# A change to a kernel

A Trainium2 kernel in Tile for eight cores. Each change is traced through the code before it is run; then its result is given, and at the end why.

## The reference

~~~python
import math
import jax, jax.numpy as jnp
from jax import lax
import numpy as np
D_MODEL = 1024
BATCH = 1
SEQ = 1024
DEPTH = 1
D_CONV = D_MODEL
CONV_WIDTH = 3
N_HEADS = 16
HEAD_DIM = 64
D_ATTN = N_HEADS * HEAD_DIM
ATTN_PATTERNS = ((128, 1), (512, 4), (2048, 16))
QB = 128
IN_COLS = 4 * D_CONV + 4 * D_ATTN + 2 * D_MODEL
EPS = 1e-6
kernel_name = "hybrid_gated_shortconv_dilated_alibi_attn"
def rms_norm(x, g):
    xf = x.astype(jnp.float32)
    y = xf * lax.rsqrt(jnp.mean(xf * xf, axis=-1, keepdims=True) + EPS)
    return (y * g.astype(jnp.float32)).astype(x.dtype)
def alibi_slopes(n_heads):
    return jnp.exp2(-8.0 * jnp.arange(1, n_heads + 1, dtype=jnp.float32) / n_heads)
def causal_depthwise_conv(u, w):
    return lax.conv_general_dilated(
        u, w.astype(u.dtype)[:, None, :], window_strides=(1,),
        padding=[(CONV_WIDTH - 1, 0)],
        dimension_numbers=("NWC", "WIO", "NWC"),
        feature_group_count=u.shape[-1])
def dilated_window_attention(q, k, v, window, dilation, slopes):
    B, S, H, Dh = q.shape
    d = dilation
    win = window // dilation
    assert win == QB
    L = S // d
    nb = -(-L // QB)
    Lp = nb * QB
    def to_sub(t):
        t = t.reshape(B, L, d, H, Dh)
        return jnp.pad(t, ((0, 0), (0, Lp - L), (0, 0), (0, 0), (0, 0)))
    qs = (to_sub(q) * (Dh ** -0.5)).reshape(B, nb, QB, d, H, Dh)
    def key_blocks(t):
        tp = jnp.pad(to_sub(t), ((0, 0), (QB, 0), (0, 0), (0, 0), (0, 0)))
        prev = tp[:, :Lp].reshape(B, nb, QB, d, H, Dh)
        cur = tp[:, QB:QB + Lp].reshape(B, nb, QB, d, H, Dh)
        return jnp.concatenate([prev, cur], axis=2)
    kb = key_blocks(k)
    vb = key_blocks(v)
    s = jnp.einsum("bnqrhe,bnkrhe->bnrhqk", qs, kb,
                   preferred_element_type=jnp.float32)
    q_loc = jnp.arange(QB)[:, None] + QB
    k_loc = jnp.arange(2 * QB)[None, :]
    delta = q_loc - k_loc
    key_sub = jnp.arange(nb)[:, None] * QB - QB + jnp.arange(2 * QB)[None, :]
    valid = ((delta >= 0) & (delta <= win))[None] & (key_sub >= 0)[:, None, :]
    bias = -slopes[:, None, None] * (d * delta).astype(jnp.float32)[None]
    s = jnp.where(valid[None, :, None, None], s + bias, -jnp.inf)
    m = jnp.max(s, axis=-1, keepdims=True)
    p = jnp.exp(s - m)
    den = jnp.sum(p, axis=-1)
    lse = m[..., 0] + jnp.log(den)
    o = jnp.einsum("bnrhqk,bnkrhe->bnqrhe", p, vb.astype(jnp.float32))
    o = o / jnp.transpose(den, (0, 1, 4, 2, 3))[..., None]
    o = o.reshape(B, Lp, d, H, Dh)[:, :L].reshape(B, S, H, Dh)
    lse = jnp.transpose(lse, (0, 1, 4, 2, 3)).reshape(B, Lp, d, H)[:, :L].reshape(B, S, H)
    return o, lse
def mixture_of_dilations(q, k, v, slopes):
    outs, lses = [], []
    for window, dilation in ATTN_PATTERNS:
        o, lse = dilated_window_attention(q, k, v, window, dilation, slopes)
        outs.append(o)
        lses.append(lse)
    alpha = jax.nn.softmax(jnp.stack(lses, axis=0), axis=0)
    o = jnp.sum(alpha[..., None] * jnp.stack(outs, axis=0), axis=0)
    return o.astype(q.dtype)
def hybrid_mixer(h, w_in, b_merge, conv_w, w_out_conv, w_out_attn, w_o):
    B, S, _ = h.shape
    proj = jnp.einsum("bsd,dc->bsc", h, w_in)
    splits = np.cumsum([D_CONV] * 4 + [D_ATTN] * 4 + [D_MODEL])
    xc, bg, cg, zc, q, k, v, za, g_conv, g_attn = jnp.split(proj, splits, axis=-1)
    c = causal_depthwise_conv(cg * xc, conv_w)
    y_conv = jnp.einsum("bsc,cd->bsd", jax.nn.silu(zc) * bg * c, w_out_conv)
    shp = (B, S, N_HEADS, HEAD_DIM)
    o = mixture_of_dilations(q.reshape(shp), k.reshape(shp), v.reshape(shp),
                             alibi_slopes(N_HEADS)).reshape(B, S, D_ATTN)
    y_attn = jnp.einsum("bsc,cd->bsd", jax.nn.silu(za) * o, w_out_attn)
    g_conv = jax.nn.sigmoid(g_conv + b_merge[:D_MODEL])
    g_attn = jax.nn.sigmoid(g_attn + b_merge[D_MODEL:])
    merged = g_conv * y_conv + g_attn * y_attn
    return jnp.einsum("bsd,de->bse", merged, w_o)
def setup_float32(seed: int = 0) -> dict:
    key = jax.random.key(0)
    ks = jax.random.split(key, 10)
    f32 = jnp.float32
    x = jax.random.normal(ks[0], (BATCH, SEQ, D_MODEL), f32)
    norm_g = 1.0 + 0.02 * jax.random.normal(ks[1], (DEPTH, D_MODEL), f32)
    w_in = jax.random.normal(ks[2], (DEPTH, D_MODEL, IN_COLS), f32) * D_MODEL ** -0.5
    b_merge = 0.01 * jax.random.normal(ks[3], (DEPTH, 2 * D_MODEL), f32)
    conv_w = jax.random.normal(ks[4], (DEPTH, CONV_WIDTH, D_CONV), f32) * CONV_WIDTH ** -0.5
    w_out_conv = jax.random.normal(ks[5], (DEPTH, D_CONV, D_MODEL), f32) * D_CONV ** -0.5
    w_out_attn = jax.random.normal(ks[6], (DEPTH, D_ATTN, D_MODEL), f32) * D_ATTN ** -0.5
    w_o = jax.random.normal(ks[7], (DEPTH, D_MODEL, D_MODEL), f32) * D_MODEL ** -0.5
    final_g = 1.0 + 0.02 * jax.random.normal(ks[8], (D_MODEL,), f32)
    return {"x": x, "norm_g": norm_g, "w_in": w_in, "b_merge": b_merge,
            "conv_w": conv_w, "w_out_conv": w_out_conv, "w_out_attn": w_out_attn,
            "w_o": w_o, "final_g": final_g}
def reference_float32(x, norm_g, w_in, b_merge, conv_w, w_out_conv, w_out_attn, w_o, final_g):
    h = x
    for layer in range(DEPTH):
        u = rms_norm(h, norm_g[layer])
        h = h + hybrid_mixer(u, w_in[layer], b_merge[layer], conv_w[layer],
                             w_out_conv[layer], w_out_attn[layer], w_o[layer])
    return rms_norm(h, final_g)
_drawn_inputs = setup_float32
def setup_float32(seed=0):
    import zlib
    import numpy as np
    out = dict(_drawn_inputs(seed))
    spreads = {}
    factors = {'norm_g': 3.994, 'b_merge': 29.547, 'final_g': 8.952}
    for name, (base, spread) in spreads.items():
        noise = np.random.default_rng([zlib.crc32(name.encode()), seed]).standard_normal(out[name].shape)
        drawn = base * np.exp(spread * noise) if base else spread * noise
        out[name] = __import__('jax').numpy.asarray(drawn.astype(out[name].dtype))
    for name, factor in factors.items():
        out[name] = (out[name] * factor).astype(out[name].dtype)
    return out
def setup_inputs():
    return {k: jnp.asarray(v).astype(jnp.bfloat16) for k, v in setup_float32(0).items()}
def reference(**inputs):
    out = reference_float32(**{k: v.astype(jnp.float32) for k, v in inputs.items()})
    return jax.tree.map(lambda v: v.astype(jnp.bfloat16), out)
~~~

## The kernel

This version passes the check below.

~~~python
import numpy as np
import concourse.bass as bass
from concourse import mybir
from concourse.masks import make_identity
from concourse.libnrt import PhysicalAddress
from concourse.replica_groups import get_dma_mask_from_physical
AF = mybir.ActivationFunctionType
ALU = mybir.AluOpType
BF = mybir.dt.bfloat16
F32 = mybir.dt.float32
F32R = mybir.dt.float32r
G8 = [list(range(8))]
EPS = 1e-6
NEG = -1.0e30
AGROUPS = (((0, 4), (4, 8)), ((0, 8),))
BGROUPS = (((1, 4), (4, 8)), ((1, 4), (4, 8)))
PIECES = tuple((k, k + 1) for k in range(8))
PSEM = (0, 1, 2, 3, 4, 5, 6, 12)
ALL = ("core_a", "core_b", "hbm")
ORDER = (3, 2, 1, 0, 7, 6, 5, 4)
ARRIVE = {6: 13.7, 7: 16.7, 2: 18.1, 0: 19.6, 3: 21.2, 1: 22.7, 8: 24.2, 9: 25.7}
LAT = 0.13
DBG = 0
XA = 656
RSAT = 2
UPOOL = (7,)
STEPS = (((0, 2), (2, 4), (4, 6), (6, 8)), ((0, 2), (2, 4), (4, 5), (5, 6), (6, 8)))
QKAT = 13.7
TWO = ("mm", "lg0", "lg1", "p0", "p1", "pts0", "pts1", "th3")
class Op:
    pass
class Sched:
    def __init__(self, slots):
        self.ops, self.free = [], {r: [0.0] * n for r, n in slots.items()}
        self.now = None
    def op(self, eng, dur, fn, deps=(), at=0.0, prio=0.0, acq=(), rel=()):
        o = Op()
        o.eng, o.dur, o.fn, o.at, o.prio, o.acq, o.rel = eng, dur, fn, at, prio, acq, list(rel)
        o.deps = [d for d in deps if d is not None]
        o.n, o.end = len(self.ops), None
        self.ops.append(o)
        return o
    def hold(self, slot, o):
        self.free[slot][0] = None
        o.slot = {slot: 0}
        o.taker = {slot: o}
        o.rel.append(slot)
    def link(self):
        taken = set()
        for o in self.ops:
            o.slot = getattr(o, "slot", {})
            o.taker = getattr(o, "taker", {})
            for r in o.rel:
                seen, wave = set(), [o]
                while r not in o.taker:
                    wave = [d for w in wave for d in w.deps if d not in seen]
                    seen.update(wave)
                    for d in wave:
                        if r in d.acq and (r, d.n) not in taken:
                            taken.add((r, d.n))
                            o.taker[r] = d
                            break
    def next(self, r):
        return min(((t, i) for i, t in enumerate(self.free[r]) if t is not None), default=None)
    def buf(self, r):
        return f"{r}_{self.now.slot[r]}"
    def emit(self, clock):
        self.link()
        todo = list(self.ops)
        while todo:
            best = None
            for eng, now in clock.items():
                ready = []
                for o in todo:
                    if o.eng != eng or any(d.end is None for d in o.deps) or any(self.next(r) is None for r in o.acq):
                        continue
                    t = max([o.at] + [d.end + (LAT if d.eng != eng else 0.0) for d in o.deps])
                    t = max([t] + [self.next(r)[0] + LAT for r in o.acq])
                    ready.append((t, o))
                if not ready:
                    continue
                first = min(t for t, _ in ready)
                start = max(first, now if eng != "NET" else 0.0)
                _, _, t, o = min((o.prio, o.n, t, o) for t, o in ready if t <= start + 1e-9)
                start = max(t, start)
                if best is None or (start, o.n) < best[:2]:
                    best = (start, o.n, o)
            start, _, o = best
            for r in o.acq:
                o.slot[r] = self.next(r)[1]
                self.free[r][o.slot[r]] = None
            o.end = start + o.dur
            if o.eng != "NET":
                clock[o.eng] = o.end
            for r in o.rel:
                self.free[r][o.taker[r].slot[r]] = o.end
            todo.remove(o)
            if DBG: print("%8.3f %7.3f %s %s" % (start, o.dur, o.eng, o.prio))
            self.now = o
            if o.fn is not None:
                o.fn()
        return clock
def input_shard_spec():
    return {"conv_w": (None, None, ALL), "x": (None, ALL, None)}
def _tables():
    q = np.arange(128)[:, None]
    j = np.arange(1024)[None, :]
    delta = q + 896 - j
    c = np.zeros(delta.shape, np.int64)
    for window, d in ((128, 1), (512, 4), (2048, 16)):
        c += (delta >= 0) & (delta % d == 0) & (delta <= window)
    logc = np.where(c > 0, np.log(np.maximum(c, 1).astype(np.float64)), NEG).astype(np.float32)
    slopes = np.exp2(-8.0 * np.arange(1, 17) / 16).astype(np.float32)
    sl = np.zeros((128, 16), np.float32)
    sl[:, :] = -slopes[None, :]
    pair = (np.arange(128)[:, None] % 32 == np.arange(128)[None, :] % 32).astype(np.float32)
    return logc, sl, pair
def kernel(tc, ins, outs):
    nc = tc.nc
    logc_np, sl_np, pair_np = _tables()
    logc_d = nc.inline_tensor(logc_np)
    sl_d = nc.inline_tensor(sl_np)
    pair_d = nc.inline_tensor(pair_np)
    x, w_in = ins["x"][0], ins["w_in"][0]
    out = outs[0][0]
    with (
        tc.sbuf_pool(name="const", bufs=1) as cp,
        tc.sbuf_pool(name="work", bufs=2) as wp2,
        tc.sbuf_pool(name="slots", bufs=1) as wp,
        tc.psum_pool(name="ps", bufs=1) as ps,
    ):
        ub = cp.tile([128, 8192], BF, name="ub")
        uh = [
            ub[:, a * 1024 : b * 1024].rearrange("p (r k s) -> p r k s", r=8, k=b - a) for a, b in PIECES
        ]
        rsrow = cp.tile([1, 8, 128], F32R, name="rsrow")
        rb = [cp.tile([128, 8, 64], BF, name=f"rb{i}") for i in range(2)]
        ra = [cp.tile([128, 8, 64], BF, name=f"ra{i}") for i in range(2)]
        rg = [[cp.tile([128, 8, 64], BF, name=f"rg{i}{t}") for t in range(2)] for i in range(2)]
        od = nc.dram_tensor("o_all", [2, 2, 8, 32, 1024], BF)[:, :, :, :, :]
        xd = nc.dram_tensor("x_all", [1024, 1024], BF)[:, :]
        with tc.collective(
            replica_groups=G8,
            shared_outs=[*uh] + [t[:] for t in (rsrow, *rb, *ra, *rg[0], *rg[1])] + [xd, od],
            sems=13,
        ) as cc:
            with tc.manual_schedule():
                _body(tc, nc, cc, cp, wp, wp2, ps, ins, x, w_in, out, pair_d, sl_d, logc_d, ub, uh, rsrow, rb, ra, rg, xd, od)
def _body(tc, nc, cc, cp, wp, wp2, ps, ins, x, w_in, out, pair_d, sl_d, logc_d, ub, uh, rsrow, rb, ra, rg, xd, od):
    xo = cp.tile([128, 1024], BF, name="xo")
    nc.sync.dma_start(out=xo[:, 0:XA], in_=x[:, 0:XA])
    grow = cp.tile([8, 128], BF, name="grow")
    nc.scalar.dma_start(out=grow[:], in_=ins["norm_g"][0].rearrange("(k p) -> k p", k=8))
    nc.scalar.dma_start(out=xo[:, XA:1024], in_=x[:, XA:1024])
    warm = cp.tile([128, 512], BF, name="warm")
    nc.vector.memset(warm[:], 0.0)
    mhalf = cp.tile([128, 1], F32, name="mhalf")
    nc.vector.memset(mhalf[:], -0.5)
    epst = cp.tile([128, 1], F32, name="epst")
    nc.vector.memset(epst[:], EPS)
    tiny = cp.tile([128, 1], F32, name="tiny")
    nc.scalar.activation(tiny[:], mhalf[:], AF.Sqrt, scale=-1.0)
    idn = cp.tile([128, 128], BF, name="idn")
    make_identity(nc, idn[:])
    idn_r = cp.tile([128, 128], F32R, name="idn_r")
    nc.gpsimd.tensor_copy(idn_r[:], idn[:])
    ones = cp.tile([1, 128], F32, name="ones")
    nc.vector.memset(ones[:], 1.0)
    ones_r = cp.tile([1, 128], F32R, name="ones_r")
    nc.vector.tensor_copy(ones_r[:], ones[:])
    pid = nc.sync.partition_id()
    wvz = cp.tile([128, 8, 256], BF, name="wvz")
    wst = {g: cp.tile([128, 8, 128], BF, name=f"w{g}")[:] for g in (0, 1, 2, 3, 4, 5, 8, 9)}
    wst[6] = wvz[:, :, 0:128]
    wst[7] = wvz[:, :, 128:256]
    def load_w(g, k0=0, k1=8):
        return nc.sync.dma_start(
            out=wst[g][:, k0:k1, :],
            in_=w_in[k0 * 128 : k1 * 128, bass.ds(pid * 128 + g * 1024, 128)].rearrange("(k p) c -> p k c", p=128),
        )
    load_w(4, 0, 3)
    load_w(5, 0, 3)
    xr = cp.tile([128, 1024], BF, name="xr")
    nc.gpsimd.memset(xr[0:64, :], 0.0)
    xq = [cp.tile([128, 256], BF, name=f"xq{c}") for c in range(2)]
    pair = cp.tile([128, 128], F32, name="pair")
    wps = ps.tile([128, 512], F32, name="mm_0")
    def warm_up(*widths):
        for w in widths:
            nc.tensor.matmul(wps[:, 0:w], warm[:, 0:128], warm[:, 0:w], start=True, stop=True)
    ss = cp.tile([128, 2], F32, name="ss")
    rt = cp.tile([128, 1], F32, name="rt")
    rs = cp.tile([128, 1], F32R, name="rs")
    rs_row = cp.tile([1, 128], F32R, name="rs_row")
    junk = wp.tile([128, 1024], BF, name="junk", tag="p0_0")
    warm_up(512, 512, 512, 512)
    gps = ps.tile([128, 8], BF, name="o")
    nc.tensor.transpose(gps[:], grow[:], idn[0:8, 0:8])
    gf = cp.tile([128, 8], F32, name="gf")
    nc.vector.tensor_copy(gf[:], gps[:])
    nc.scalar.activation(junk[:, 0:XA], xo[:, 0:XA], AF.Square, scale=1.0 / 32, accum_out=ss[:, 0:1])
    tps = [
        ps.tile([128, k1 - k0, 128], BF, name=t) for (k0, k1), t in zip(PIECES[:5], ("pt", "s0", "s1", "o", "mm_1"))
    ]
    uss = [cp.tile([128, k1 - k0, 128], BF, name=f"us{j}") for j, (k0, k1) in enumerate(PIECES)]
    def turn(j, *widths):
        for k in range(*PIECES[j]):
            nc.tensor.transpose(tps[j][:, k - PIECES[j][0], :], xo[:, k * 128 : (k + 1) * 128], idn[:])
        warm_up(*widths)
    def evict(j, act):
        for k in range(*PIECES[j]):
            o, i, g = uss[j][:, k - PIECES[j][0], :], tps[j][:, k - PIECES[j][0], :], gf[:, k : k + 1]
            if act:
                nc.scalar.activation(o, i, AF.Copy, scale=g)
            else:
                nc.vector.tensor_scalar(o, i, g, None, ALU.mult)
    unmet = {}
    def sent(sem, inc, dst, last=True):
        total, dsts = unmet.pop(sem, (0, []))
        total, dsts = total + inc, [*dsts, dst]
        if last:
            cc.wait_inc(cc.sems[sem], total, acquire=dsts)
        else:
            unmet[sem] = total, dsts
    def send(j):
        inc = cc.remote_dma_broadcast_einops(
            uh[j], uss[j][:], remote_sem=cc.sems[PSEM[j]], repeat="R p k s -> S p R k s"
        )
        sent(PSEM[j], inc, uh[j])
    def more_w(k0, k1):
        for g in (4, 5):
            nc.gpsimd.memset(wst[g][:, k0 : k0 + 1, 0:2], 0.0)
            load_w(g, k0, k1)
    turn(0, 256)
    evict(0, False)
    send(0)
    turn(1, 256)
    evict(1, False)
    send(1)
    more_w(3, 6)
    nc.vector.tensor_tensor_reduce(
        junk[:, XA:1024], xo[:, XA:1024], xo[:, XA:1024], 1.0 / 1024, EPS, ALU.mult, ALU.add, ss[:, 1:2]
    )
    turn(2, 256)
    turn(3, 256)
    turn(4, 256)
    evict(3, True)
    evict(2, False)
    send(2)
    nc.scalar.activation(rt[:], ss[:, 0:1], AF.Sqrt, bias=ss[:, 1:2])
    with nc.allow_low_precision(reason="the rows' scales are rounded once, to 12 bits"):
        nc.vector.reciprocal(rs[:], rt[:])
    rest = ps.tile([128, 3, 128], BF, name="pt")
    tps.extend(rest[:, j : j + 1, :] for j in range(3))
    turn(5)
    turn(6)
    turn(7, 256)
    evict(5, True)
    evict(4, False)
    evict(6, True)
    evict(7, True)
    rp = ps.tile([1, 128], F32, name="o")
    nc.tensor.matmul(rp[:], rs[:], idn_r[:], start=True, stop=True)
    nc.vector.tensor_copy(rs_row[:], rp[:])
    inc = cc.remote_dma_broadcast_einops(rsrow[:], rs_row[:], remote_sem=cc.sems[7], repeat="R p f -> S p R f")
    cc.wait_inc(cc.sems[7], inc, acquire=[rsrow[:]])
    send(3)
    send(4)
    more_w(6, 8)
    send(5)
    send(6)
    send(7)
    nc.gpsimd.memset(wvz[:, 0:1, 0:2], 0.0)
    load_w(6, 0, 4)
    load_w(6, 4, 8)
    nsl = cp.tile([128, 2], F32, name="nsl")
    nc.sync.dma_start(out=nsl[:], in_=sl_d[:, bass.ds(pid * 2, 2)])
    logc = cp.tile([128, 1024], F32, name="logc")
    nc.gpsimd.memset(logc[:, 0:2], 0.0)
    nc.sync.dma_start(out=logc[:], in_=logc_d[:, :])
    load_w(7)
    load_w(2)
    load_w(0)
    cw = cp.tile([128, 3], BF, name="cw")
    nc.sync.dma_start(out=cw[:], in_=ins["conv_w"][0].rearrange("t p -> p t"))
    load_w(3)
    load_w(1)
    bm = cp.tile([128, 2], BF, name="bm")
    for t in range(2):
        nc.sync.dma_start(
            out=bm[:, t : t + 1],
            in_=ins["b_merge"][0][bass.ds(pid * 128 + t * 1024, 128)].rearrange("(p o) -> p o", o=1),
        )
    load_w(8)
    load_w(9)
    wo = []
    for n in ("w_out_attn", "w_out_conv"):
        t = cp.tile([128, 8, 1024], BF, name=n)
        nc.sync.dma_start(out=t[:], in_=ins[n][0].rearrange("(k p) e -> p k e", p=128))
        wo.append(t)
    woa, woc = wo
    wof = ub[:].rearrange("p (k e) -> p k e", k=8)
    fg = cp.tile([128, 256], BF, name="fg")
    for q in range(4):
        nc.sync.dma_start(
            out=fg[q * 32 : (q + 1) * 32, :],
            in_=ins["final_g"][q * 256 : (q + 1) * 256].unsqueeze(0).broadcast_to((32, 256)),
        )
    nc.sync.dma_start(out=pair[:], in_=pair_d[:, :])
    pair_r = cp.tile([128, 128], F32R, name="pair_r")
    pid2 = nc.partition_id([mybir.EngineType.SP, mybir.EngineType.Activation, mybir.EngineType.Pool])
    delta = wp.tile([128, 1024], F32, name="lg0_0")
    nc.gpsimd.iota(delta[:], [[-1, 1024]], base=896, channel_multiplier=1, allow_small_or_imprecise_dtypes=True)
    def of_k(tiles, k):
        j = next(j for j, (a, b) in enumerate(PIECES) if a <= k < b)
        return tiles[j][:, :, k - PIECES[j][0], :]
    un = [cp.tile([128, 8, b - a, 128], BF, name=f"un{i}") for i, (a, b) in enumerate(PIECES)]
    def ut(k, r0, r1):
        return of_k(un, k)[:, r0:r1, :]
    sc = Sched({t: 2 if t in TWO else 1 for t in ("s0", "s1", "pt", "o", *TWO)})
    op = sc.op
    def psum(tag, shape, dt=F32):
        return ps.tile(shape, dt, name=sc.buf(tag) if tag in TWO else tag)
    qT = cp.tile([128, 1024], BF, name="qT")
    kT = cp.tile([128, 1024], BF, name="kT")
    pq = ps.tile([128, 1024], F32, name="s0")
    pk = ps.tile([128, 1024], F32, name="s1")
    rsf = wp.tile([128, 1024], F32, name="rsf", tag="lg1_0")
    rsh = wp.tile([128, 8, 128], BF, name="rsh", tag="p1_0")
    def spread_scales():
        rps = []
        for hf in range(2):
            rps.append(ps.tile([128, 4, 128], F32, name=f"mm_{hf}"))
            nc.tensor.matmul(rps[hf][:], ones_r[:], rsrow[:, hf * 4 : hf * 4 + 4, :], start=True, stop=True)
        for hf in range(2):
            (nc.scalar.copy, nc.vector.tensor_copy)[hf](rsh[:, hf * 4 : hf * 4 + 4, :], rps[hf][:])
        for hf in range(2):
            nc.scalar.copy(rsf[:, hf * 512 : hf * 512 + 512], rps[hf][:].rearrange("p r s -> p (r s)"))
    for i, (k0, k1) in enumerate(PIECES):
        for p, g in ((pq, 4), (pk, 5)):
            for hf in range(2):
                for k in range(k0, k1):
                    nc.tensor.matmul(
                        p[:, hf * 512 : (hf + 1) * 512],
                        wst[g][:, k, :],
                        of_k(uh, k)[:, hf * 4 : hf * 4 + 4, :],
                        start=k == 0,
                        stop=k == 7,
                    )
        if i == RSAT:
            spread_scales()
    for k in range(8):
        (nc.gpsimd if k in UPOOL else nc.vector).tensor_tensor(of_k(un, k), of_k(uh, k), rsh[:], ALU.mult)
    def qk_evict(hf):
        hc = slice(hf * 512, (hf + 1) * 512)
        return (
            op("DVE", 0.6, lambda: nc.vector.tensor_tensor(kT[:, hc], pk[:, hc], rsf[:, hc], ALU.mult), at=QKAT),
            op(
                "DVE",
                0.6,
                lambda: nc.vector.scalar_tensor_tensor(qT[:, hc], pq[:, hc], 0.125, rsf[:, hc], ALU.mult, ALU.mult),
                at=QKAT,
            ),
        )
    ev0, ev1 = qk_evict(0), qk_evict(1)
    sc.hold("s0", ev1[1])
    sc.hold("s1", ev1[0])
    vb = cp.tile([128, 8, 128], BF, name="vb")
    sz = cp.tile([128, 8, 128], BF, name="sz")
    expset = op("ACT", 1.3, None, deps=[ev0[1], ev1[1]])
    def seq_unit(w, i0, at, prio):
        box = []
        def part(j):
            if j == 0:
                box.append(psum("mm", [128, 4, 128]))
            for k in range(8):
                nc.tensor.matmul(
                    box[0][:, j, :],
                    ut(k, i0 + j, i0 + j + 1).rearrange("p r s -> p (r s)"),
                    w[:, k, :],
                    start=k == 0,
                    stop=k == 7,
                )
        last = None
        for j in range(4):
            last = op("PE", 0.526, lambda j=j: part(j), deps=[last], at=at, prio=prio, acq=["mm"] if j == 0 else [])
        return last, box
    def unit(g, hf, prio):
        box = []
        def part(k0):
            if k0 == 0:
                box.append(psum("mm", [128, 512]))
            for k in range(k0, k0 + 2):
                nc.tensor.matmul(
                    box[0][:], wst[g][:, k, :], ut(k, hf * 4, hf * 4 + 4), start=k == 0, stop=k == 7
                )
        last = None
        for k0 in range(0, 8, 2):
            last = op(
                "PE", 0.526, lambda k0=k0: part(k0), deps=[last], at=ARRIVE[g], prio=prio, acq=["mm"] if k0 == 0 else []
            )
        return last, box
    v_done = {}
    sz_done = {}
    def v_unit(i0):
        pe, box = seq_unit(wst[6], i0, ARRIVE[6], 1)
        v_done[i0] = op("DVE", 0.6, lambda: nc.vector.tensor_copy(vb[:, i0 : i0 + 4, :], box[0][:]), deps=[pe], rel=["mm"], prio=1)
    def za_unit(i0, prio):
        pe, box = seq_unit(wst[7], i0, ARRIVE[7], prio)
        th = []
        def tanh():
            th.append(wp.tile([128, 4, 128], BF, name="th", tag=sc.buf("th3")))
            nc.scalar.activation(th[0][:], box[0][:], AF.Tanh, scale=0.5)
        t = op("ACT", 0.48, tanh, deps=[pe, expset], prio=prio, acq=["th3"])
        sz_done[i0] = op(
            "DVE",
            0.6,
            lambda: nc.vector.scalar_tensor_tensor(sz[:, i0 : i0 + 4, :], th[0][:], 1.0, box[0][:], ALU.add, ALU.mult),
            deps=[t],
            rel=["mm", "th3"],
            prio=prio,
        )
    v_unit(0)
    v_unit(4)
    za_unit(0, 3)
    za_unit(4, 30)
    bias = [None, None]
    def make_bias(h):
        bias[h] = cp.tile([128, 1024], F32, name=f"bias{h}")
        nc.vector.scalar_tensor_tensor(bias[h][:], delta[:], nsl[:, h : h + 1], logc[:], ALU.mult, ALU.add)
    b_done = [op("DVE", 1.2, lambda h=h: make_bias(h), at=15.2, prio=2) for h in range(2)]
    u = cp.tile([128, 1026], BF, name="u")
    nc.gpsimd.memset(u[:, 0:2], 0.0)
    cwf = cp.tile([128, 3], F32, name="cwf")
    cw_done = op("DVE", 0.07, lambda: nc.vector.tensor_copy(cwf[:], cw[:]), at=21.0, prio=29)
    bmh = cp.tile([128, 2], F32, name="bmh")
    bm_done = op("DVE", 0.07, lambda: nc.vector.tensor_scalar(bmh[:], bm[:], 0.5, None, ALU.mult), at=25.0, prio=29)
    recv = {}
    u_done = []
    def conv(hf, prio):
        b0 = hf * 512
        cgs, cv, th2, szc = [], [], [], []
        def e_cg():
            cgs.append(wp2.tile([128, 512], BF, name="cgs"))
            nc.scalar.copy(cgs[0][:], bcg[0][:])
        def e_xc():
            nc.vector.tensor_tensor(u[:, 2 + b0 : 514 + b0], bxc[0][:], cgs[0][:], ALU.mult)
        def tap0():
            cv.append(wp2.tile([128, 512], F32, name="cv"))
            nc.gpsimd.tensor_scalar(cv[0][:], u[:, b0 : b0 + 512], cwf[:, 0:1], None, ALU.mult)
        def tap(t):
            nc.vector.scalar_tensor_tensor(
                cv[0][:], u[:, b0 + t : b0 + t + 512], cwf[:, t : t + 1], cv[0][:], ALU.mult, ALU.add
            )
        def e_th():
            th2.append(wp2.tile([128, 512], F32, name="th2"))
            nc.scalar.activation(th2[0][:], bzc[0][:], AF.Tanh, scale=0.5)
        def e_zc():
            szc.append(wp2.tile([128, 512], F32, name="szc"))
            nc.vector.scalar_tensor_tensor(szc[0][:], th2[0][:], 1.0, bzc[0][:], ALU.add, ALU.mult)
        sa = cp.tile([128, 512], BF, name=f"sa{hf}")
        def e_bg():
            nc.vector.scalar_tensor_tensor(szc[0][:], szc[0][:], 0.5, bbg[0][:], ALU.mult, ALU.mult)
        def e_sa():
            nc.vector.tensor_tensor(sa[:], szc[0][:], cv[0][:], ALU.mult)
        def send():
            inc = cc.remote_dma_broadcast_einops(
                ra[hf][:], sa[:], remote_sem=cc.sems[9 + hf], rearrange="R p (S s) -> S p R s"
            )
            sent(9 + hf, inc, ra[hf][:], False)
        pcg, bcg = unit(2, hf, prio)
        o1 = op("ACT", 0.48, e_cg, deps=[pcg, expset], rel=["mm"], prio=prio)
        pxc, bxc = unit(0, hf, prio)
        o2 = op("DVE", 0.6, e_xc, deps=[pxc, o1, *u_done], rel=["mm"], prio=prio)
        u_done.append(o2)
        o3 = op("POOL", 1.6, tap0, deps=[o2, cw_done], prio=prio)
        o4 = op("DVE", 0.66, lambda: tap(1), deps=[o3], prio=prio + 1)
        o5 = op("DVE", 0.66, lambda: tap(2), deps=[o4], prio=prio + 1)
        pzc, bzc = unit(3, hf, prio)
        o6 = op("ACT", 0.48, e_th, deps=[pzc, expset], prio=prio)
        o7 = op("DVE", 0.6, e_zc, deps=[o6], rel=["mm"], prio=prio)
        pbg, bbg = unit(1, hf, prio)
        o8 = op("DVE", 0.6, e_bg, deps=[pbg, o7], rel=["mm"], prio=prio)
        o9 = op("DVE", 0.6, e_sa, deps=[o8, o5], prio=prio)
        o10 = op("POOL", 0.2, send, deps=[o9], prio=prio)
        sent_c.append(o10)
    sent_c = []
    tanhs = []
    def gates(hf, prios):
        done = []
        for t in (1, 0):
            prio = prios[t]
            sg = cp.tile([128, 512], BF, name=f"sg{hf}{t}")
            pe, box = unit(8 + t, hf, prio)
            th3 = []
            def tanh(t=t, th3=th3, box=box):
                th3.append(wp.tile([128, 512], BF, name="th3", tag=sc.buf("th3")))
                nc.scalar.activation(th3[0][:], box[0][:], AF.Tanh, bias=bmh[:, t : t + 1], scale=0.5)
            def fin(sg=sg, th3=th3):
                nc.vector.tensor_scalar(sg[:], th3[0][:], 0.5, 0.5, ALU.mult, ALU.add)
            def send(t=t, sg=sg):
                sem = 11 if hf and t == 0 else 9 + hf
                inc = cc.remote_dma_broadcast_einops(
                    rg[hf][t][:], sg[:], remote_sem=cc.sems[sem], rearrange="R p (S s) -> S p R s"
                )
                sent(sem, inc, rg[hf][t][:], t == 0 or hf == 1)
                if hf == t == 0:
                    load_x()
            o1 = op("ACT", 0.6, tanh, deps=[pe, expset, bm_done], rel=["mm"], acq=["th3"], prio=prio)
            tanhs.append(o1)
            o2 = op("DVE", 0.25, fin, deps=[o1], rel=["th3"], prio=prio)
            done.append(op("POOL", 0.2, send, deps=[o2, *done, sent_b[hf], sent_c[hf], None if hf else sent_x], prio=prio))
        for k, o in ((("g", hf, 0), done[1]), (("g", hf, 1), done[1 - hf]), (("a", hf), done[1 - hf])):
            recv[k] = op("NET", 3.0, None, deps=[o])
        if hf:
            recv["b", 1] = op("NET", 3.0, None, deps=[done[0]])
        else:
            recv["x"] = op("NET", 6.0, None, deps=[done[1]])
        return done
    ogT = cp.tile([128, 8, 128], BF, name="ogT")
    ogs = {0: [], 1: []}
    qz = [cp.tile([128, 256], BF, name=f"qz{h}") for h in range(2)]
    for h in range(2):
        nc.gpsimd.memset(qz[h][64 - h * 64 : 128 - h * 64, :], 0.0)
    def make_qz():
        for h in range(2):
            hs = slice(h * 64, (h + 1) * 64)
            nc.gpsimd.tensor_copy(qz[h][hs, :], qT[hs, 0:256])
    qz_done = op("POOL", 1.0, make_qz, deps=[ev0[1]], prio=1)
    shared = {}
    def attend(qb, prio):
        n = (qb + 1) * 128
        off = 512 if qb == 2 else 0
        i0 = qb // 4 * 4
        s, p, pts = [None, None], [None, None], [None, None]
        st = {}
        def qk():
            for c0 in range(0, n, 512):
                for h in range(2):
                    hs = slice(h * 64, (h + 1) * 64)
                    if c0 == 0:
                        s[h] = psum(f"s{h}", [128, 1024])
                    c1 = min(c0 + 512, n)
                    if qb < 2:
                        nc.tensor.matmul(s[h][:, :n], qz[h][:, qb * 128 : n], kT[:, :n], start=True, stop=True)
                    else:
                        nc.tensor.matmul(s[h][:, c0:c1], qT[hs, qb * 128 : n], kT[hs, c0:c1], start=True, stop=True)
            if qb == 3:
                for h in range(2):
                    hs = slice(h * 64, (h + 1) * 64)
                    nc.tensor.matmul(s[h][:, 512:896], qT[hs, 256:384], kT[hs, 0:384], start=True, stop=True)
        def mx(h):
            st["lg", h] = wp.tile([128, 1024], F32, name=f"lg{h}", tag=sc.buf(f"lg{h}"))
            st["m", h] = cp.tile([128, 1], F32, name=f"m{h}_{qb}")
            nc.vector.tensor_tensor_reduce(
                st["lg", h][:, :n],
                s[h][:, off : off + n],
                bias[h][:, 896 - qb * 128 : 1024],
                -1.0,
                3.0e38,
                ALU.add,
                ALU.min,
                st["m", h][:],
            )
        def ex(h):
            p[h] = wp.tile([128, 1024], BF, name=f"p{h}", tag=sc.buf(f"p{h}"))
            st["den", h] = cp.tile([128, 1], F32, name=f"den{h}_{qb}")
            nc.scalar.activation(
                p[h][:, :n], st["lg", h][:, :n], AF.Exp, bias=st["m", h][:], scale=-1.0, accum_out=st["den", h][:]
            )
        def rd(h):
            st["rden", h] = cp.tile([128, 1], F32, name=f"rden{h}_{qb}")
            nc.vector.reciprocal(st["rden", h][:], st["den", h][:])
        def tr(h):
            st["pt", h] = psum("pt", [128, 1024], BF)
            for kb in range(qb + 1):
                ks = slice(kb * 128, (kb + 1) * 128)
                nc.tensor.transpose(st["pt", h][:, ks], p[h][:, ks], idn[:])
        def cpy(h):
            pts[h] = wp.tile([128, 1024], BF, name=f"pts{h}", tag=sc.buf(f"pts{h}"))
            (nc.vector.tensor_copy, nc.scalar.copy)[h](pts[h][:, :n], st["pt", h][:, :n])
        def pv(h):
            if h == 0:
                st["o"] = psum("o", [128, 128])
            hs = slice(h * 64, (h + 1) * 64)
            for kb in range(qb + 1):
                ks = slice(kb * 128, (kb + 1) * 128)
                nc.tensor.matmul(st["o"][:, hs], pts[h][:, ks], vb[:, kb, hs], start=kb == 0, stop=kb == qb)
        def scale(h):
            if h == 0:
                st["og"] = cp.tile([128, 128], BF, name=f"og_{qb}")
            hs = slice(h * 64, (h + 1) * 64)
            nc.vector.scalar_tensor_tensor(
                st["og"][:, hs], st["o"][:, hs], st["rden", h][:], sz[:, qb, hs], ALU.mult, ALU.mult
            )
        def out_t():
            st["ot"] = psum("o", [128, 128], BF)
            nc.tensor.transpose(st["ot"][:], st["og"][:], idn[:])
        def out_c():
            nc.scalar.activation(ogT[:, qb, :], st["ot"][:], AF.Copy, scale=0.5)
        k = n / 1024
        if qb == 2:
            s, o_qk, before = shared["s"]
        else:
            d = 1.052 * k if qb < 2 else 0.22 + 0.526 * k + (0.2 if qb == 3 else 0.0)
            o_qk = op("PE", d, qk, deps=[*ev0, *ev1, qz_done if qb < 2 else None], prio=prio, acq=["s0", "s1"])
            before = [None, None]
        o_ex, o_rd, o_pv = [], [], []
        o_mx = [
            op("DVE", 0.07 + 1.07 * k, lambda h=h: mx(h), deps=[o_qk, b_done[h], before[h]], prio=prio, rel=[f"s{h}"] if qb != 3 else [], acq=[f"lg{h}"])
            for h in range(2)
        ]
        if qb == 3:
            shared["s"] = (s, o_qk, o_mx)
        o_cp = []
        for h in range(2):
            o_ex.append(op("ACT", 0.28 + 0.85 * k, lambda h=h: ex(h), deps=[o_mx[h], expset], prio=prio, acq=[f"p{h}"], rel=[f"lg{h}"]))
            o_rd.append(op("DVE", 0.08, lambda h=h: rd(h), deps=[o_ex[h]], prio=prio))
            o_tr = op("PE", 0.526 * k, lambda h=h: tr(h), deps=[o_ex[h]], prio=prio, acq=["pt"], rel=[f"p{h}"])
            o_cp.append(
                op(
                    ("DVE", "ACT")[h],
                    (0.07 + 0.53 * k, 0.06 + 0.85 * k)[h],
                    lambda h=h: cpy(h),
                    deps=[o_tr],
                    prio=prio,
                    rel=["pt"],
                    acq=[f"pts{h}"],
                )
            )
        for h in range(2):
            o_pv.append(
                op(
                    "PE",
                    0.01 + 0.265 * k,
                    lambda h=h: pv(h),
                    deps=[o_cp[h], v_done[0], v_done[i0], *o_pv],
                    prio=prio,
                    acq=["o"] if h == 0 else [],
                    rel=[f"pts{h}"],
                )
            )
        o_sc = []
        for h in range(2):
            o_sc.append(
                op(
                    "DVE",
                    0.2,
                    lambda h=h: scale(h),
                    deps=[o_rd[h], o_pv[1], sz_done[i0], *o_sc],
                    prio=prio,
                    rel=["o"] if h == 1 else [],
                )
            )
        o_t = op("PE", 0.066, out_t, deps=o_sc, prio=prio - 0.5, acq=["o"])
        ogs[qb // 4].append(op("ACT", 0.16, out_c, deps=[o_t], prio=prio - 0.5, rel=["o"]))
    for i, qb in enumerate(ORDER):
        attend(qb, 4 + i)
    def send_attn(hf):
        inc = cc.remote_dma_broadcast_einops(
            rb[hf][:],
            ogT[:, hf * 4 : hf * 4 + 4, :].rearrange("p a b -> p (a b)"),
            remote_sem=cc.sems[(8, 10)[hf]],
            rearrange="R p (S s) -> S p R s",
        )
        sent((8, 10)[hf], inc, rb[hf][:], hf == 0)
    sent_b = []
    for hf in range(2):
        o1 = op("POOL", 0.2, lambda hf=hf: send_attn(hf), deps=ogs[hf], prio=0)
        if hf == 0:
            recv["b", 0] = op("NET", 3.0, None, deps=[o1])
        sent_b.append(o1)
    def send_x():
        inc = cc.remote_dma_broadcast_einops(xd, xo[:], remote_sem=cc.sems[9], repeat="R p f -> S (R p) f")
        sent(9, inc, xd, False)
    def load_x():
        nc.sync.dma_start(out=xr[64:128, :], in_=xd[bass.ds(pid * 64 + 512, 64), :])
        for c in range(2):
            for q in range(4):
                nc.sync.dma_start(
                    out=xq[c][q * 32 : (q + 1) * 32, :],
                    in_=xd[bass.ds(pid * 64 + c * 32, 32), q * 256 : (q + 1) * 256],
                )
    def load_wo():
        nc.gpsimd.tensor_copy(pair_r[:], pair[:])
        nc.gpsimd.memset(wof[:, 0:1, 0:2], 0.0)
        for k0, k1 in ((0, 4), (4, 8)):
            nc.sync.dma_start(
                out=wof[:, k0:k1, :],
                in_=ins["w_o"][0][k0 * 128 : k1 * 128, :].rearrange("(k p) e -> p k e", p=128),
            )
    sent_x = op("POOL", 0.2, send_x, deps=[sent_b[0]], prio=0)
    conv(0, 40)
    g0 = gates(0, (45, 44))
    op("POOL", 0.2, load_wo, deps=g0, prio=45)
    conv(1, 50)
    gates(1, (51, 51))
    mgs, gas = {}, {}
    def y_piece(hf, r0, rn, w, src, t, c, tag, deps, at, prio, fine=None):
        box = []
        rows = slice(r0, r0 + rn)
        d = 0.526 * rn / 64
        def part(m0):
            if m0 == c or fine:
                box.append(psum(tag if m0 == c else fine, [128, 4, rn]))
            for m_ in range(m0, m0 + 2):
                for k in range(8):
                    nc.tensor.matmul(
                        box[-1][:, m_ - c, :],
                        w[:, k, m_ * 128 : (m_ + 1) * 128],
                        src[:, k, rows],
                        start=k == 0,
                        stop=k == 7,
                    )
        def gate(j0=0, j1=4):
            if j0 == 0:
                gas[hf, r0, c, t] = cp.tile([128, 4, rn], F32, name=f"g{t}{c}")
            js = slice(j0, j1)
            nc.vector.tensor_tensor(
                gas[hf, r0, c, t][:, js, :], box[j0 // 2 if fine else 0][:, js, :], rg[hf][t][:, c + j0 : c + j1, rows], ALU.mult
            )
        def merge(j0=0, j1=4):
            if j0 == 0:
                mgs[hf, r0, c] = cp.tile([128, 4, rn], BF, name=f"mg{c}")
            js = slice(j0, j1)
            nc.vector.tensor_tensor(
                mgs[hf, r0, c][:, js, :], gas[hf, r0, c, 1][:, js, :], gas[hf, r0, c, 0][:, js, :], ALU.add
            )
        o1 = op("PE", d, lambda: part(c), deps=deps, at=at, prio=prio, acq=[tag])
        o2 = op("PE", d, lambda: part(c + 2), deps=[o1], prio=prio, acq=[fine] if fine else [])
        if fine:
            return [
                op(
                    "DVE",
                    0.2,
                    lambda f=f, j=j: f(j, j + 2),
                    deps=[(o1, o2)[j // 2], recv["g", hf, t]],
                    prio=prio + i * 0.1,
                    rel=[] if i else [fine if j else tag],
                )
                for j in (0, 2)
                for i, f in enumerate((gate, merge))
            ][-1]
        e = 0.07 + 0.27 * rn / 64
        o3 = op("DVE", e, gate, deps=[o2, recv["g", hf, t]], prio=prio, rel=[tag])
        return op("DVE", e, merge, deps=[o3], prio=prio) if t == 0 else o3
    def y_rows(hf, r0, rn, tags, prios):
        a0 = y_piece(hf, r0, rn, woa, rb[hf], 1, 0, tags[0], [recv["b", hf]], 32.9, prios[0])
        a1 = y_piece(hf, r0, rn, woa, rb[hf], 1, 4, tags[1], [recv["b", hf], a0], 32.9, prios[0])
        c0 = y_piece(hf, r0, rn, woc, ra[hf], 0, 0, tags[2], [recv["a", hf], a0], 39.2, prios[1])
        c1 = y_piece(hf, r0, rn, woc, ra[hf], 0, 4, tags[3], [recv["a", hf], a1], 39.2, prios[1], "s0" if hf else None)
        return c0, c1
    def z_rows(hf, tz, tp, mdone, mg, prios, zero):
        yos, done, zs, sums, weighed = [], [], [], [], []
        fs = [cp.tile([128, 2], F32R, name=f"fs{hf}{c}") for c in range(1 + hf)]
        fr = [cp.tile([128, 2], F32, name=f"fr{hf}{c}") for c in range(1 + hf)]
        if hf:
            for f in fs:
                nc.gpsimd.tensor_copy(f[:], epst[:, 0:1].broadcast_to((128, 2)))
        def finish(i, cs, deps):
            pf = []
            def pairs():
                pf.append(psum(tp[i], list(fs[i].shape)))
                nc.tensor.matmul(pf[0][:], pair_r[:], fs[i][:], start=True, stop=True)
            def last(c, j):
                nc.vector.tensor_scalar(yos[c][:], zgs[c][:], fr[i][:, j : j + 1], None, ALU.mult)
            p = 1 + i
            o5 = op("PE", 0.24, pairs, deps=deps, prio=p, acq=[tp[i]])
            o6 = op("ACT", 0.2, lambda: nc.scalar.activation(fr[i][:], pf[0][:], AF.Sqrt, bias=epst[:]), deps=[o5, sq_set], prio=p, rel=[tp[i]])
            o7 = op("DVE", 0.08, lambda: nc.vector.reciprocal(fr[i][:], fr[i][:]), deps=[o6], prio=p)
            for j, c in enumerate(cs):
                done.append(op("DVE", 0.3, lambda c=c, j=j: last(c, j), deps=[o7, weighed[c]], prio=p))
        zgs = [cp.tile([128, 256], BF if hf else F32, name=f"zg{hf}{c}") for c in range(2)]
        for c in range(2):
            yos.append(cp.tile([128, 256], BF, name=f"yo{hf}{c}"))
            box = []
            def first(c=c, box=box):
                box.append(psum(tz, [128, 256]))
                for q in range(4):
                    nc.tensor.matmul(
                        box[0][q * 32 : (q + 1) * 32, :],
                        idn[:, 64 + c * 32 : 96 + c * 32],
                        xr[:, q * 256 : (q + 1) * 256],
                        start=True,
                        stop=False,
                        tile_position=(0, q * 32),
                    )
            def part(k0, k1, box=box, c=c):
                if hf == 0 and k0 == 0:
                    box.append(psum(tz, [128, 256]))
                for k in range(k0, k1):
                    for q in range(4):
                        nc.tensor.matmul(
                            box[0][q * 32 : (q + 1) * 32, :],
                            mg(c, k),
                            wof[:, k, q * 256 : (q + 1) * 256],
                            start=hf == 0 and k == 0,
                            stop=k == 7,
                            tile_position=(0, q * 32),
                        )
            def add_x(c=c, box=box):
                nc.vector.tensor_tensor(zgs[c][:], box[0][:], xq[c][:], ALU.add)
            def square(c=c, box=box):
                junk2 = wp2.tile([128, 256], BF, name=f"junk2_{c}")
                acc = fs[0][:, c : c + 1] if hf == 0 else fs[c][:, 0:1]
                with nc.allow_low_precision(reason="the finished sum is rounded once, to 12 bits, for the sum over quarters"):
                    nc.scalar.activation(
                        junk2[:], (zgs[c] if hf == 0 else box[0])[:], AF.Square, scale=1.0 / 32, accum_out=acc
                    )
            def weigh(c=c, box=box):
                nc.vector.tensor_tensor(zgs[c][:], (zgs[c] if hf == 0 else box[0])[:], fg[:], ALU.mult)
            p = 1 + c
            o2 = op("PE", 0.13, first, deps=[recv["x"], *zero], prio=prios[c] - 3, acq=[tz]) if hf else None
            for k0, k1 in STEPS[hf and c]:
                o2 = op(
                    "PE",
                    0.131 * (k1 - k0),
                    lambda f=part, k0=k0, k1=k1: f(k0, k1),
                    deps=[o2, mdone[c][k0 // 4], *zs],
                    at=57.0,
                    prio=prios[c],
                    acq=[tz] if hf == 0 and k0 == 0 else [],
                )
            zs = [o2]
            if hf == 0:
                o2 = op("DVE", 0.34, add_x, deps=[o2, recv["x"]], prio=p, rel=[tz])
            o3 = op("ACT", 0.3 if hf else 0.36, square, deps=[o2], prio=p)
            sums.append(o3)
            weighed.append(op("DVE", 0.34, weigh, deps=[o2, o3], prio=p, rel=[tz] if hf else []))
            if hf:
                finish(c, [c], [o3])
        if hf == 0:
            finish(0, [0, 1], sums)
        return yos, done
    sq_set = op(
        "ACT", 1.3, lambda: nc.scalar.activation(tiny[:], mhalf[:], AF.Sqrt, scale=-1.0), deps=[*tanhs, *ogs[1]], prio=51
    )
    m0 = y_rows(0, 0, 64, ["mm"] * 4, (47, 47))
    yo0, y0_done = z_rows(
        0, "mm", ("o", "o"), (m0, m0), lambda c, k: mgs[0, 0, k // 4 * 4][:, k % 4, c * 32 : c * 32 + 32], (52, 52.1), m0
    )
    def chip_core(pa, rank):
        cores = (PhysicalAddress.from_phys(pa.phys - pa.phys % 8 + i, pa.node_id) for i in range(8))
        return next(c for c in cores if c.to_logical() % 8 == rank)
    def mask_of(src, dst):
        return 0xFFFF if src.phys == dst.phys else get_dma_mask_from_physical(src.phys, dst.phys)
    def to_first(hf, yos, groups, sem0):
        for arm in tc.SwitchCoreId([mybir.EngineType.Pool], n=128):
            me = arm.logical % 8
            dst = chip_core(arm.pa, 0)
            sem = sem0
            for c in range(2):
                if me < groups[c][0][0]:
                    sem += len(groups[c])
                    continue
                cc.remote_dma(
                    od[hf, c, me].rearrange("p (q f) -> q p f", q=4),
                    yos[c][:],
                    remote_sem=cc.sems[sem + next(i for i, (r0, r1) in enumerate(groups[c]) if r0 <= me < r1)],
                    pid=dst.pnc,
                    routing_id=dst.rid,
                    dma_engine_mask=mask_of(arm.pa, dst),
                )
                sem += len(groups[c])
            sem = sem0
            if me == 0:
                for c in range(2):
                    for r0, r1 in groups[c]:
                        n = sum(mask_of(chip_core(arm.pa, r), dst).bit_count() for r in range(r0, r1))
                        cc.wait_inc(cc.sems[sem], n, acquire=[od[hf, c, r0:r1]])
                        sem += 1
    def send_a():
        to_first(0, yo0, AGROUPS, 0)
    a_sent = op("POOL", 0.2, send_a, deps=y0_done, prio=52)
    m1 = y_rows(1, 0, 64, ["s0", "s1", "pt", "o"], (65, 65))
    yo1, y1_done = z_rows(
        1, "mm", ("s0", "s1"), (m1, m1), lambda c, k: mgs[1, 0, k // 4 * 4][:, k % 4, c * 32 : c * 32 + 32], (80, 80.1), y0_done
    )
    op("POOL", 0.0, None, deps=[*y1_done, a_sent, sq_set])
    sc.emit({"PE": 13.7, "DVE": 13.6, "ACT": 13.0, "POOL": 14.0, "NET": 0.0})
    for t in yo0:
        nc.gpsimd.memset(t[:, 0:2], 0.0)
    to_first(1, yo1, BGROUPS, 3)
    rows = out.rearrange("(h r c p) e -> h c r p e", h=2, r=8, c=2)
    def store(queue, hf, c, groups):
        for r0, r1 in groups[c]:
            queue.dma_start(out=rows[hf, c, r0:r1], in_=od[hf, c, r0:r1])
    def own(queue, c):
        queue.dma_start(out=rows[1, c, 0].rearrange("p (q f) -> q p f", q=4), in_=yo1[c][:])
    with tc.If(pid2 == 0):
        store(nc.sync, 0, 0, AGROUPS)
        store(nc.sync, 0, 1, AGROUPS)
    with tc.If(pid2 == 0):
        own(nc.sync, 0)
        own(nc.gpsimd, 1)
        store(nc.sync, 1, 0, BGROUPS)
        store(nc.scalar, 1, 1, BGROUPS)
~~~

## The check

Each version is built for the chip and then run in the instruction-level simulator with its race detector on. The run must end, and the outputs must be finite and agree with the reference within bounds. A version can fail by a data race, a semaphore race, a deadlock, NaN or inf, wrong values, a read of memory that it has not written, or a refusal by the build. The simulator fills memory that was never written with NaN and refuses most reads of bytes that still belong to an earlier tile. Tile gives a tile its slot at its first write; tiles of one tag take their slots in the order in which the code first writes them, while other ready work may be reordered; a deadlock over slots is found when the kernel is built. The race detector takes semaphore waits and drains, with what follows from them, as order. Queue order serves between TensorE's matmuls and transposes, except in the row-tile case below; on another engine it does not order a compute instruction's write after an earlier compute instruction's read, whatever the distance. It also counts as data races, when nothing orders them, two engines on one PSUM bank and 32-partition quadrant, reads included; two matmuls from different row tiles of one tiling mode into one bank and quadrant; and two Pool instructions in which different Q7 cores both read or both write the same 16 partitions, the cores being counted from each operand's start partition. A wait on an engine's compute instruction covers its earlier compute instructions. Most reads of SBUF or PSUM bytes last written under another tensor's name are refused, padding included.

## Change 1, to the kernel above

~~~diff
--- before.py
+++ after.py
@@ -12,7 +12,7 @@
 G8 = [list(range(8))]
 EPS = 1e-6
 NEG = -1.0e30
-AGROUPS = (((0, 4), (4, 8)), ((0, 8),))
+AGROUPS = (((1, 4), (4, 8)), ((1, 8),))
 BGROUPS = (((1, 4), (4, 8)), ((1, 4), (4, 8)))
 PIECES = tuple((k, k + 1) for k in range(8))
 PSEM = (0, 1, 2, 3, 4, 5, 6, 12)
@@ -684,7 +684,7 @@
     def load_wo():
         nc.gpsimd.tensor_copy(pair_r[:], pair[:])
         nc.gpsimd.memset(wof[:, 0:1, 0:2], 0.0)
-        for k0, k1 in ((0, 4), (4, 8)):
+        for k0, k1 in ((0, 8),):
             nc.sync.dma_start(
                 out=wof[:, k0:k1, :],
                 in_=ins["w_o"][0][k0 * 128 : k1 * 128, :].rearrange("(k p) e -> p k e", p=128),
@@ -878,20 +878,22 @@
     )
     op("POOL", 0.0, None, deps=[*y1_done, a_sent, sq_set])
     sc.emit({"PE": 13.7, "DVE": 13.6, "ACT": 13.0, "POOL": 14.0, "NET": 0.0})
-    for t in yo0:
-        nc.gpsimd.memset(t[:, 0:2], 0.0)
-    to_first(1, yo1, BGROUPS, 3)
     rows = out.rearrange("(h r c p) e -> h c r p e", h=2, r=8, c=2)
     def store(queue, hf, c, groups):
         for r0, r1 in groups[c]:
             queue.dma_start(out=rows[hf, c, r0:r1], in_=od[hf, c, r0:r1])
-    def own(queue, c):
-        queue.dma_start(out=rows[1, c, 0].rearrange("p (q f) -> q p f", q=4), in_=yo1[c][:])
+    def own(queue, hf, c):
+        queue.dma_start(out=rows[hf, c, 0].rearrange("p (q f) -> q p f", q=4), in_=(yo0, yo1)[hf][c][:])
     with tc.If(pid2 == 0):
+        for c in range(2):
+            own(nc.sync, 0, c)
         store(nc.sync, 0, 0, AGROUPS)
         store(nc.sync, 0, 1, AGROUPS)
+    for t in yo0:
+        nc.gpsimd.memset(t[:, 0:2], 0.0)
+    to_first(1, yo1, BGROUPS, 3)
     with tc.If(pid2 == 0):
-        own(nc.sync, 0)
-        own(nc.gpsimd, 1)
+        own(nc.sync, 1, 0)
+        own(nc.gpsimd, 1, 1)
         store(nc.sync, 1, 0, BGROUPS)
         store(nc.scalar, 1, 1, BGROUPS)
~~~

### Trace

1. The hunks in order.
   - `AGROUPS` goes from `((0, 4), (4, 8)), ((0, 8),)` to `((1, 4), (4, 8)), ((1, 8),)`. It touches `to_first(0, ...)`, sems 0 to 2, the `od[0]` regions and the half-0 stores.
   - `load_wo` issues one `w_o` DMA over k 0..8 instead of two over 0..4 and 4..8. It touches `wof`, a view of `ub`.
   - `own` gains `hf` and picks `yo0` or `yo1`.
   - The first `tc.If` gains two `own(nc.sync, 0, c)` DMAs, from `yo0[c]` to `rows[0, c, 0]`.
   - The `yo0` memsets and `to_first(1, ...)` move from before the first `If` to after it.
   - The second `If` calls `own` with the extra argument 1.

2. `AGROUPS`, sender side. The guard is `if me < groups[c][0][0]: sem += len(groups[c]); continue`.
   - me = 0: 0 < 1 for c = 0, so sem goes 0 to 2; 0 < 1 for c = 1, so sem goes 2 to 3. Core 0 sends nothing.
   - me = 3: c = 0 has 1 <= 3 < 4, index 0, sem 0; then c = 1 starts at sem 2 with index 0, sem 2.
   - me = 7: c = 0 gives index 1, sem 1; c = 1 gives sem 2.

   Could `next(...)` run out for some rank? Ranks 1 to 7 all lie in a group of both columns, and rank 0 never reaches the call.

3. `AGROUPS`, receiver side. The waits are `n = sum(mask_of(chip_core(arm.pa, r), dst).bit_count() for r in range(r0, r1))`.
   - Sem 0 sums ranks 1..3, sem 1 sums ranks 4..7, and sem 2 sums ranks 1..7.
   - The senders on sem 0 are exactly ranks 1 to 3 at c = 0. On sem 1 they are ranks 4 to 7. On sem 2 they are ranks 1 to 7 at c = 1.

   A leftover 16 from core 0's own mask `0xFFFF` would hang the wait, but rank 0 has left both the sum and the sends. Three groups still use sems 0 to 2, so `sem0 = 3` for half 1 does not collide: half 1 has four groups on 3, 4, 5 and 6.

4. Do sems 0 to 2 now meet their earlier use for pieces 0 to 2 differently? Each piece was waited through `sent(PSEM[j], ...)`. A core's `yo0` depends on `recv["b", 0]`, `recv["a", 0]` and the gates, which come from every core after it consumed its pieces. That chain is untouched, and fewer increments arrive.

5. Coverage of `out` on core 0, half 0. `store(nc.sync, 0, 0, AGROUPS)` writes r 1..3 and 4..7. `store(nc.sync, 0, 1, AGROUPS)` writes r 1..7. `own(nc.sync, 0, c)` writes `rows[0, c, 0]` for c = 0 and 1. All 16 (c, r) blocks are written once. `od[0, c, 0]` is now never written; is it read? The stores read `od[0, c, 1:4]`, `[4:8]` and `[1:8]`, which equal the `acquire=[od[hf, c, r0:r1]]` regions. No unwritten slab is read.

6. Layout and legality of `own(…, 0, c)`. `rows[0, c, 0]` is [32, 1024], and its view `p (q f) -> q p f` is [4, 32, 256]. The source `yo0[c][:]` is [128, 256] BF, from `yos.append(cp.tile([128, 256], BF, ...))`. Partition q*32 + p holds row p, columns q*256 onward: the z matmul writes `box[0][q * 32 : (q + 1) * 32, :]` from `wof[:, k, q * 256 : ...]`. That is the same map that `od[hf, c, me].rearrange("p (q f) -> q p f", q=4)` used for sending. Both sides are BF, so SP issues no casting DMA. Row index h=0, r=0, c, p is core 0's row c*32 + p of half 0, matching `xd` offset `pid * 64 + c * 32`.

7. Who writes `yo0` before the read? `last` writes `yos[c][:]` in full on DVE, in ops inside `y0_done`, emitted by `sc.emit` before the first `If`. The new DMA on SP is therefore a tracked read after write on a named tile.

8. The moved memsets: `for t in yo0: nc.gpsimd.memset(t[:, 0:2], 0.0)` overwrites bytes that `own(nc.sync, 0, c)` is reading. Had they stayed where they were, core 0 would have stored zeros in two columns. They now follow the `If`, so the zeros come second in program order. Is the Pool write held until the SP DMA has read? The overlap is `yo0[c][:, 0:2]`, the same tile, and dependencies are traced per tile access, so a write-after-read wait on the DMA's completion is due. The data then reaches `out` intact.

9. That wait crosses a conditional: on cores 1 to 7 the `own` DMAs never run. Could Pool wait for increments that never come? The block is `tc.If(pid2 == 0)`, Tile's own conditional, scheduled as one unit, with its semaphores generated by Tile. How it balances the counts of an untaken block is not on the printed lines. The kernel already relied on arms of unequal content: half 1's `to_first` sends nothing on core 0. But no earlier printed line waits outside an `If` on a DMA inside one. This stays the least certain place. The printed code shows no failure.

10. The same memsets also wait for half 0's remote reads of `yo0`, which core 0's arm no longer issues. Tracking spans the arms of `SwitchCoreId`; the count on an arm without a send is again Tile's balancing. The lines do not show it.

11. A cycle on core 0? Pool runs `send_a`, whose waits need only the sends of ranks 1 to 7. Those ranks wait on nothing from core 0 beyond the gate and attention exchanges already sent. SP's stores follow Pool's acquisition, the memsets follow the SP reads, and `to_first(1)` follows them. Ranks 1 to 7 skip the `If` and send half 1 without core 0. The chain has no back edge.

12. The delayed `to_first(1)` against the stores: half 1's arrivals land in `od[1]` under sems 3 to 6, while the first `If` reads `od[0]`. They are disjoint. The second `If` reads `od[1, c, 1:4]` and `[4:8]`, still after the acquire in `to_first(1)`.

13. `load_wo`: `((0, 8),)` gives `wof[:, 0:8, :]`, [128, 8, 1024], from `w_o` rows 0..1023 viewed as p k e. The size and form match the `w_out_attn` load. Descriptors are 128*8 runs of 2 KiB over 16 engines, 64 each, far below the Trainium skill's limit of 65,535 on the DMA page.

14. Do readers of `ub` finish first? The memset touches only `wof[:, 0:1, 0:2]`, inside piece 0. The DMA itself overlaps all eight pieces, whose readers are the q/k matmuls (PE) and the `un` products on DVE, with Pool for k = 7. All were issued earlier on the same tensor, so the waits fall on the DMA. One DMA now carries the union of what two carried. The z matmuls read `wof[:, k, ...]` after it, only later in time.

15. The second `If`: `own(nc.sync, 1, 0)` and `own(nc.gpsimd, 1, 1)` select `yo1[0]` and `yo1[1]`, as before. No other caller of `own` remains with the old signature.

16. Weighing: counts, regions and layouts agree, and the memset that could have spoiled `yo0` moved behind the read. The riskiest new access is SP's read of `yo0` inside the conditional followed by Pool's memset. It closes on the order of `own(nc.sync, 0, c)` before `nc.gpsimd.memset(t[:, 0:2], 0.0)` on one tracked tile. The remaining doubt is the waits across the conditional in steps 9 and 10, which would show as a hang or a race. The forecast is a pass.

Verdict before the run: it passes the check (chance of passing: 77 in 100).

### Result

The version passed the check.

## Why change 1 passed

A near version gave wrong values:

~~~text
AssertionError: relative error 2.438874e-02 > 2e-2
assert 0.024388740378911002 < 0.02
~~~

From that version to this one:

~~~diff
--- before.py
+++ after.py
@@ -272,5 +272,6 @@
     send(7)
     nc.gpsimd.memset(wvz[:, 0:1, 0:2], 0.0)
-    load_w(6)
+    load_w(6, 0, 4)
+    load_w(6, 4, 8)
     nsl = cp.tile([128, 2], F32, name="nsl")
     nc.sync.dma_start(out=nsl[:], in_=sl_d[:, bass.ds(pid * 2, 2)])
@@ -878,7 +879,4 @@
     op("POOL", 0.0, None, deps=[*y1_done, a_sent, sq_set])
     sc.emit({"PE": 13.7, "DVE": 13.6, "ACT": 13.0, "POOL": 14.0, "NET": 0.0})
-    for t in yo0:
-        nc.gpsimd.memset(t[:, 0:2], 0.0)
-    to_first(1, yo1, BGROUPS, 3)
     rows = out.rearrange("(h r c p) e -> h c r p e", h=2, r=8, c=2)
     def store(queue, hf, c, groups):
@@ -892,4 +890,7 @@
         store(nc.sync, 0, 0, AGROUPS)
         store(nc.sync, 0, 1, AGROUPS)
+    for t in yo0:
+        nc.gpsimd.memset(t[:, 0:2], 0.0)
+    to_first(1, yo1, BGROUPS, 3)
     with tc.If(pid2 == 0):
         own(nc.sync, 1, 0)
~~~

The place most easily broken is core 0's own half-0 rows. They no longer travel through `od`; `own(nc.sync, 0, c)` reads `yo0[c][:]` directly. Pool also zeroes `t[:, 0:2]` of both `yo0` tiles. Tile keeps program order on one tile, so whichever line is written first decides what SP reads. Here `own(nc.sync, 0, c)` is written first and the `memset` after it, so the zeroing is a write after read and the stored rows are whole.

The near version wrote the loop `for t in yo0: nc.gpsimd.memset(t[:, 0:2], 0.0)` before the `If`. The order was then legal but wrong: SP read zeros. Partition q*32 + p holds columns from q*256, so two tile columns become eight output columns on 64 rows, 512 of 1,048,576 elements. If those carry average energy, that alone is about 0.022 of relative error. With ordinary rounding it fits the printed 0.0244 against 0.02. No race was reported, as expected for ordered accesses. The deciding rule comes from the code's order; the message shows its effect.

In the original kernel the early zeroing was harmless: `own` read only `yo1`, and core 0's half-0 rows went through `od` by sends that precede the zeroing.

The rank counts also agree: ranks 1 to 7 send, and the same ranks are summed.

The trace in hindsight. Step 8 decided it, and predicted the near version's failure. Its words "zeros in two columns" are false for the output: two tile columns in four quarters make eight output columns, on 64 rows. Step 11 is false in "Pool runs `send_a`, whose waits" and "SP's stores follow Pool's acquisition": `cc.wait_inc` executes nothing and holds no engine; the stores that read `od[0, c, r0:r1]` wait for the counts themselves. Its list "the gate and attention exchanges" also leaves out core 0's conv products and `x` rows, which ranks 1 to 7 need as well; core 0 sends these without waiting for any output of half 0. Its finding of no cycle stands. Steps 9 and 10 left Tile's balancing across conditional arms as an unseen matter; the run settles it for the simulator, and for `cc` counts the join pads the smaller arms up. The chip was not run.

To carry over. When a tile gains a new reader, find every later-purpose overwrite of that tile, such as a small memset, and check that it is written after the read: Tile enforces program order, so a misplaced write gives ordered but wrong values and no race report.
